# A change to a kernel

A Trainium2 kernel in raw Bass. Each change is traced through the code before it is run; then its result is given, and at the end why.

## The inputs

From the reference program:

~~~python
D_MODEL = 1024
BATCH = 1
SEQ = 256
DEPTH = 1
DEC_BATCH = 1
DEC_SEQ = 64
PAST_LEN = 128
CHUNK = 64
QBLOCK = 128
GLA_HEADS = 4
GLA_DK = D_MODEL // 8
GLA_DV = D_MODEL // 4
GLA_LOW_RANK = 16
GLA_TAU = 16.0
SB_HEADS = 16
SB_DH = D_MODEL // SB_HEADS
N_GROUPS = 4
EXPERTS_PER_GROUP = 8
N_EXPERTS = N_GROUPS * EXPERTS_PER_GROUP
TOP_K_IN_GROUP = 2
EXPERT_FF = D_MODEL // 2
DEEPNORM_ALPHA = (2.0 * DEPTH) ** 0.25
DEEPNORM_BETA = (8.0 * DEPTH) ** -0.25
LN_EPS = 1e-5
GLA_QK = GLA_HEADS * GLA_DK
GLA_V = GLA_HEADS * GLA_DV
SB_W = SB_HEADS * SB_DH
IN_SPLITS = (GLA_QK, GLA_QK, GLA_V, GLA_V, GLA_LOW_RANK, SB_W, SB_W, SB_W, D_MODEL, D_MODEL)
IN_WIDTH = sum(IN_SPLITS)
IN_OFFSETS = tuple(int(o) for o in np.cumsum(IN_SPLITS)[:-1])
kernel_name = "streaming_gla_stickbreak_hmoe"
~~~

The reference program's inputs, by name, type and shape:

~~~text
x_prompt: float32 [1, 256, 1024]
x_sample: float32 [1, 64, 1024]
cache_sb_k: float32 [1, 1, 128, 16, 64]
cache_sb_v: float32 [1, 1, 128, 16, 64]
state_gla: float32 [1, 1, 4, 128, 256]
c_prompt: float32 [1, 1024]
c_sample: float32 [1, 1024]
w_cond: float32 [1, 1024, 6144]
b_cond: float32 [1, 6144]
w_in: float32 [1, 1024, 8208]
w_gla_a2: float32 [1, 16, 512]
b_gla_a: float32 [1, 512]
gla_norm_g: float32 [1, 4, 256]
w_branch_a: float32 [1, 1024, 1024]
w_branch_b: float32 [1, 1024, 1024]
w_out: float32 [1, 1024, 1024]
ln1_g: float32 [1, 1024]
ln1_b: float32 [1, 1024]
w_group: float32 [1, 1024, 4]
b_group: float32 [1, 4]
w_router: float32 [1, 1024, 32]
b_router: float32 [1, 32]
w_exp_gate: float32 [1, 32, 1024, 512]
w_exp_up: float32 [1, 32, 1024, 512]
w_exp_down: float32 [1, 32, 512, 1024]
ln2_g: float32 [1, 1024]
ln2_b: float32 [1, 1024]
~~~

## The kernel

This version passes the check below. Parts that the changes do not touch are left out, as marked.

~~~python
from contextlib import ExitStack
import concourse.bass as bass
from concourse import mybir
F32 = mybir.dt.float32
F32R = mybir.dt.float32r
BF16 = mybir.dt.bfloat16
I32 = mybir.dt.int32
ALU = mybir.AluOpType
ACT = mybir.ActivationFunctionType
AXX = mybir.AxisListType.X
P = 128
D = 1024
KT = D // P
SEQ, DSEQ, PAST = 256, 64, 128
T = SEQ + DSEQ
TR = (128, 128, 64)
TC = (slice(0, 128), slice(128, 256), slice(256, 320))
GH, DK, DV = 4, 128, 256
SH, SD = 16, 64
RANK = 16
NG, EPG = 4, 8
E = NG * EPG
# ... lines 23 to 25 left out
ALPHA = 2.0 ** 0.25
# ... lines 27 to 30 left out
SLOTS = 64
OVER = (2 * T) // SLOTS
ROUNDS = -(-T // SLOTS) - 1
CB = 512
CW = KT * CB
# ... lines 36 to 38 left out
LAST_ORDER = (0, 2, 1)
# ... lines 40 to 46 left out
def projection_groups():
# ... lines 48 to 52 left out
    def cond(c, slot=None):
        chunk("cond", c * CB, slot)
# ... lines 55 to 60 left out
    def project(name, i, matrix, first, engine="act"):
# ... lines 62 to 68 left out
    for n, c in enumerate(COND_ORDER):
# ... lines 70 to 91 left out
    for c in range(2):
        chunk("out", c * CB, OUT_SLOTS[c])
# ... lines 94 to 98 left out
PROJ_BANKS = 3
PROJECTIONS = [n for n, g in enumerate(GROUPS) if g[0] not in EXTRA + ("lra", "out")]
# ... lines 101 to 104 left out
def build(nc, a, out):
    ctx = ExitStack()
    with ctx:
# ... lines 108 to 111 left out
        ident = sb("ident", [P, P])
# ... lines 113 to 119 left out
        slot_iota = sb("slot_iota", [P, 2 * SLOTS])
        iota_i = sb("iota_i", [P, SLOTS], I32)
# ... lines 122 to 127 left out
        x_iota = sb("x_iota", [P, OVER])
# ... lines 129 to 140 left out
        w_lo = [sb(f"w_lo{i}", [P, KT, CB], F32R, s0_) for i in range(DENSE_RING)]
        w_hi = sb("w_hi", [P, KT, CB], F32R, s0_)
# ... lines 143 to 151 left out
        va = sb("va", [P, 3, D], F32, s1)
# ... lines 153 to 161 left out
        out_lo = [sb(f"out_lo{i}", [P, KT, CB], F32R, s1_) for i in range(2)]
        s1_.close()
        h_hi = sb("h_hi", [P, KT, T], F32R, s1)
        on = sb("on", [P, 3, D], F32, s1)
# ... lines 166 to 170 left out
        cv = sb("cv", [P, D], F32, s1)
        s1_ = ExitStack()
        w_lo.append(sb("w_lo2", [P, KT, CB], F32R, s1_))
# ... lines 174 to 179 left out
        vb = sb("vb", [P, 3, D], F32, s1)
# ... lines 181 to 220 left out
        kbtok = sb("kbtok", [P, 3, D], F32, s2)
# ... lines 222 to 230 left out
        x1 = sb("x1", [P, 3, D])
        hf = sb("hf", [P, 3, D])
        x2n = hf
        gf_rows = sb("gf_rows", [P, 2, D])
# ... lines 235 to 249 left out
        pick = sb("pick", [P, OVER])
        plan_i = sb("plan_i", [1, 2 * OVER + 1], I32)
        first_slot = sb("first_slot", [P, OVER])
        onehot = sb("onehot", [P, 3, 2 * SLOTS])
# ... lines 254 to 256 left out
        sidx = [sb(f"sidx{i}", [P, 2], I32) for i in range(6)]
        s4 = ExitStack()
        ln1 = sb("ln1", [P, 2, D], F32, s4)
        s4.close()
        xrow = [sb(f"xrow{i}", [P, CB]) for i in range(3)]
        xg = hf[:, 1, 0:CB].rearrange("p (q c s) -> p q c s", q=4, c=2)
        gs = hf[:, 0, 0:FF]
        xg_first = gf_rows[:, 0, 0:CB].rearrange("p (q c s) -> p q c s", q=4, c=2)
        gs_first = gf_rows[:, 0, CB:CB + FF]
        ystage = [sb(f"ystage{i}", [P, CB]) for i in range(3)]
# ... lines 267 to 272 stand in the diff
        gm_rows = gf_rows
        comb = [ring[3 + t // 2][:, (t % 2) * 2 * D:(t % 2 + 1) * 2 * D] for t in range(3)]
        ln2 = ring[5][:, 0:2 * D].rearrange("p (a d) -> p a d", a=2)
        ybuf = nc.dram_tensor("expert_rows", [4 * T, CB], F32, kind="Internal").ap()
        hbuf = nc.dram_tensor("expert_inputs", [2 * T, CB], F32, kind="Internal").ap()
        bank = [ctx.enter_context(nc.psum_tensor(f"bank{i}", [P, 512], F32)) for i in range(8)]
        names = """const_ready rows_in x_in lra_in misc_in vecs_in x1_in cols_t silu_ready mod_ready xn_ready xn_t xt_ready
            h_dve h_act h_pool hi_ready lo_ready lra_hi lra_lo h_moved ob_hi_ready ob_lo_ready cond_in
            proj_ready taken_act taken_dve xla_ps la_ready b_ps b_ready dec_ready exp_ready pd_ready lev_ps
            lev_taken lev_added kd_ready ke_ready ke_t ket_ready st_ps st_ready qe_ready go_ps go_ready ck_t
            ck_ready z_ready l_ready sp_ready rest_ready w_ready o_ready o_taken kb_t kb_tok on_ready on_t
            wo_hi wo_lo oa_ready oa_hi_ready oa_lo_ready sig_ready m_ready m_hi_ready m_lo_ready norm_ready
# ... lines 285 to 291 stand in the diff
        chunk_in = [sem(f"chunk_in{i}") for i in range(RING + 1)]
        class Chain:
            def __init__(self, eng, s):
                self.eng, self.s, self.n = eng, s, 0
            def add(self, ins):
                self.n += 1
                return ins.then_inc(self.s, 1)
            def done(self):
                self.eng.wait_ge(self.s, self.n)
        def consumed(i):
            return S["proj_ready"], max(n for n, g in enumerate(GROUPS) if g[3] == i) + 1
# ... lines 303 to 308 left out
        def expert_use(s, turn):
            before = sum(c[2] == s for c in DENSE) if s != COND_SLOT else 0
            return 16 * (before + turn + 1)
        USES = [len(range(b, E, 3)) for b in range(3)]
        SRC = {"cond": a["w_cond"][0], "in": a["w_in"][0], "ba": a["w_branch_a"][0], "bb": a["w_branch_b"][0],
               "out": a["w_out"][0]}
        def out_piece(q):
            c, cols_ = q // 4, slice(q % 4 * P, q % 4 * P + P)
# ... lines 317 to 321 left out
        def _(sp):
            def expert_chunk(e, q, slot):
                s = chunk_in[slot]
                dst = ring[slot]
                if q < 2:
                    w = (a["w_exp_gate"], a["w_exp_up"])[q][0]
                    src = w[bass.ds(e, 1)].rearrange("e (p k) n -> p (e k n)", k=KT)
                    sp.dma_start(dst[:, :], src).then_inc(s, 16)
                else:
                    src = a["w_exp_down"][0][bass.ds(e, 1)].rearrange("e (p f) n -> p (e f n)", f=FT)
# ... lines 332 to 345 left out
            for i in sorted(range(ND), key=freed):
# ... lines 347 to 356 left out
                src = SRC[name].rearrange("(k p) n -> p k n", p=P)[:, :, c0:c0 + CB]
# ... lines 358 to 373 left out
            half = CW // 2
            for h, (freed_by, landed) in enumerate(((S["half_ps"], (S["half_in"],) * 2), (S["gu_ps"], chunk_in[0:2]))):
                sp.wait_ge(freed_by, 1)
                for q in range(2):
                    src = (a["w_exp_gate"], a["w_exp_up"])[q][0][3].rearrange("(p k) n -> p (k n)", k=KT)
                    sp.dma_start(ring[q][:, h * half:h * half + half], src[:, h * half:h * half + half])\
# ... lines 380 to 394 left out
            n_over = sp.value_load(plan_i[0:1, 2 * OVER:2 * OVER + 1], min_val=0, max_val=OVER)
            with sp.If(n_over > 0):
                with sp.Fori(0, n_over) as i:
                    e = sp.value_load(plan_i[0:1, bass.ds(i, 1)], min_val=0, max_val=E - 1)
# ... lines 399 to 401 left out
                sp.nop()
            with sp.Else():
                sp.nop()
        @block.gpsimd
        def _(pool):
# ... lines 407 to 411 left out
            ch.add(pool.memset(ident[:, :], 0.0))
# ... lines 413 to 416 left out
            select(ident[:, :], [[-1, P]], 0, 1, 1.0, ALU.not_equal)
            ch.done()
            pool.nop().then_inc(S["const_ready"], 1)
# ... lines 420 to 446 left out
            for c in range(2):
                iota(slot_iota[:, c * SLOTS:(c + 1) * SLOTS], SLOTS, [[1, SLOTS]], -int(FAR), 0)
# ... lines 449 to 455 left out
            ch.add(pool.memset(half_base[0:SLOTS, :], 2.0 * SKIP))
            ch.done()
            ch.add(pool.memset(half_base[SLOTS:P, :], 2.0 * SKIP + 1.0))
            iota(x_iota[:, :], OVER, [[1, OVER]], 0, 0)
            for j in range(ROUNDS):
                ch.done()
                lo, hi = E * j, E * j + E
                ch.add(pool.memset(q_iota[lo:hi, 1:2], float(SLOTS * (j + 1))))
# ... lines 464 to 468 left out
            pool.nop().then_inc(S["const_ready"], 1)
            def rest(upto):
                while rests[0] < min(upto, len(PROJECTIONS)):
                    n = rests[0]
                    slot, c = DENSE[GROUPS[PROJECTIONS[n]][3]][2], slice((n % 4) * P, (n % 4 + 1) * P)
# ... lines 474 to 504 left out
            pool.dma_start(x1[:, 0:2, :], a["x_prompt"][0].rearrange("(t p) d -> p t d", p=P)).then_inc(S["x1_in"], 16)
            pool.dma_start(x1[0:64, 2, :], a["x_sample"][0]).then_inc(S["x1_in"], 16)
# ... lines 507 to 515 left out
            def gather(n, r, b, before):
                pool.wait_ge(S["sidx_ready"], n + 1)
                if before:
                    pool.wait_ge(S["xg_t"], n - 2)
                if not isinstance(n, int):
                    pool.sem_inc(S["pool_passed"], 1)
                pool.indirect_dma_start(out=xrow[b][:, :], out_offset=None, in_=hbuf[:, :],
                                        in_offset=bass.IndirectOffsetOnAxis(ap=sidx[r][:, 1:2], axis=0),
                                        bounds_check=2 * T - 1, oob_is_err=False).then_inc(S[f"gathered{b}"], 16)
            def scatter(n, r, b):
                pool.wait_ge(S["ys_ready"], n + 1)
                if not isinstance(n, int):
                    pool.sem_inc(S["pool_passed"], 1)
                pool.indirect_dma_start(out=ybuf[:, :], out_offset=bass.IndirectOffsetOnAxis(ap=sidx[r][:, 0:1], axis=0),
                                        in_=ystage[b][:, :], in_offset=None, bounds_check=4 * T - 1,
                                        oob_is_err=False).then_inc(S[f"scattered{b}"], 16)
            pool.wait_ge(S["norm_ready"], 3)
            for b in range(1, 3):
                ch.add(pool.memset(xrow[b][:, :], 0.0))
            ch.done()
            pool.wait_ge(S["hf_out"], 48)
            gather(1, 1, 1, False)
            gather(2, 2, 2, False)
            scatter(0, 0, 0)
            with pool.Fori(0, (E - 3) // 6) as it:
                for r in range(1, 7):
                    gather(it * 6 + (r + 2), (r + 2) % 6, (r + 2) % 3, True)
                    scatter(it * 6 + r, r % 6, r % 3)
# ... lines 544 to 572 stand in the diff
            X = nc.scalar
            act.dma_start(xt[:, 0:2, :], a["x_prompt"][0].rearrange("(t p) d -> p t d", p=P)).then_inc(S["x_in"], 16)
            act.dma_start(xt[0:64, 2, :], a["x_sample"][0]).then_inc(S["x_in"], 16)
            act.wait_ge(S["const_ready"], 1)
            act.dma_start(w_lra[:, :, :], a["w_in"][0].rearrange("(k p) n -> p k n", p=P)[:, :, 3072:3088]).then_inc(S["lra_in"], 16)
            act.dma_start(wa2[0:RANK, :], a["w_gla_a2"][0]).then_inc(S["lra_in"], 16)
            act.dma_start(wa2[RANK:RANK + 1, :], a["b_gla_a"]).then_inc(S["lra_in"], 16)
            act.wait_ge(S["cols_t"], 1)
            X.activation(silu_c[:, :, 0:2], bank[7][:, 0:16].rearrange("p (g k) -> p k g", g=2), ACT.Silu).then_inc(S["silu_ready"], 1)
            g = [0]
            def take(name, i):
# ... lines 584 to 587 left out
                if name == "cr":
                    ins = X.activation(crow[:, :], src[:, 0:P], ACT.Copy)
                elif name == "ct":
                    ins = X.activation(mod[:, 4 * i:4 * i + 4, :], src[:, 0:P].rearrange("p (m c) -> p m c", c=32)[:, :, 0:2],
                                       ACT.Copy)
                elif name == "lra":
                    ins = X.activation(lraT[0:RANK, :], src[0:RANK, 0:T], ACT.Copy)
                elif name == "qa":
                    ins = X.activation(qa[:, i, :], src[:, 0:T], ACT.Copy, scale=DK ** -0.5)
                elif name == "qb":
                    ins = X.activation(qb[:, i, :], src[:, 0:T], ACT.Copy, scale=SD ** -0.5)
                elif name == "ka":
                    ins = X.activation(ka[:, i, :], src[:, 0:T], ACT.Copy)
                elif name == "kb":
                    ins = X.activation(kb[:, i, 0:T], src[:, 0:T], ACT.Copy)
                elif name in ("va", "vb"):
                    ins = X.activation(vtmp[i % 2], src[:, 0:T], ACT.Copy)
                elif name in ("vat", "vbt"):
                    dst = va if name == "vat" else vb
                    X.activation(dst[:, 0:2, i * P:i * P + P], src[:, 0:2 * P].rearrange("p (t d) -> p t d", t=2), ACT.Copy)
                    ins = X.activation(dst[0:64, 2, i * P:i * P + P], src[0:64, 2 * P:3 * P], ACT.Copy)
                else:
                    dst = {"ga": ga, "gta": gta, "gtb": gtb}[name]
                    ins = X.activation(dst[:, i, :], src[:, 0:T], ACT.Copy)
                ins.then_inc(S["taken_act"], 1)
# ... lines 613 to 629 left out
            X.activation(w_lra_hi[:, :, :], w_lra[:, :, :], ACT.Copy).then_inc(S["lra_hi"], 1)
            def modulate(k):
                for g_, c in ((0, slice(0, SEQ)), (1, slice(SEQ, T))):
                    ch.add(X.activation(htmp[k][:, c], htmp[k][:, c], ACT.Identity, bias=mod[:, k, g_:g_ + 1],
                                        scale=mod[:, KT + k, g_:g_ + 1]))
                ch.done()
                X.activation(h_hi[:, k, :], htmp[k], ACT.Copy).then_inc(S["h_act"], 1)
# ... lines 637 to 645 left out
            def high(n):
# ... lines 647 to 649 left out
                c = slice((n % 4) * P, (n % 4 + 1) * P)
# ... lines 651 to 654 left out
                X.activation(w_hi[:, :, c], raw[:, :, c], ACT.Copy).then_inc(S["hi_ready"], 1)
# ... lines 656 to 659 left out
            act.dma_start(ck[1][:, :], a["cache_sb_k"][0, 0].rearrange("s h d -> s (h d)")[:, 512:D]).then_inc(S["misc_in"], 16)
# ... lines 661 to 669 left out
            for t in range(3):
                ch.add(X.activation(la[0:TR[t], t, :], la[0:TR[t], t, :], ACT.Exp, scale=-1.0))
# ... lines 672 to 684 left out
            for i, (name, j) in enumerate(second):
# ... lines 686 to 689 left out
                if i == 19:
                    act.wait_ge(S["lev_ps"], LEVELS + 1)
                    for h in range(GH):
                        X.activation(pd[0][:, h, 0:SEQ], bt[:, h, 0:SEQ], ACT.Exp, scale=-1.0, bias=bt[:, h, SEQ - 1:SEQ])
                        X.activation(pd[0][:, h, SEQ:T], bt[:, h, SEQ:T], ACT.Exp, scale=-1.0, bias=bt[:, h, T - 1:T])
# ... lines 695 to 709 left out
            def soft_exp(j):
# ... lines 711 to 716 left out
                for b in ab:
                    ch.add(X.activation(b[:, :], b[:, :], ACT.Exp, scale=-1.0))
# ... lines 719 to 744 left out
            for j in range(KT):
                act.wait_ge(S["o_taken"], j + 1)
                X.activation(ob_hi[:, j, :], obT[:, j, :], ACT.Copy).then_inc(S["ob_hi_ready"], 1)
# ... lines 748 to 753 left out
            for j in range(KT):
# ... lines 755 to 757 left out
                X.activation(oa_hi[:, j, :], ga[:, j, :], ACT.Copy).then_inc(S["oa_hi_ready"], 1)
# ... lines 759 to 761 left out
            def high_out(q):
# ... lines 763 to 765 left out
                X.activation(hi, raw, ACT.Copy).then_inc(S["wo_hi"], 1)
            for j in range(KT):
# ... lines 768 to 774 left out
                X.activation(m_hi[:, j, :], gta[:, j, :], ACT.Copy).then_inc(S["m_hi_ready"], 1)
            high_out(7)
            def modulated(t, c):
                g_, m = t // 2, TR[t]
                act.wait_ge(S["norm_t"], 2 * t + c + 1)
                for j in range(4):
                    k = 4 * c + j
                    last = X.activation(h2T[:, k, TC[t]], bank[NORM_BANKS[t][c]][:, j * P:j * P + m], ACT.Identity,
                                        bias=mod[:, 24 + k, g_:g_ + 1], scale=mod[:, 32 + k, g_:g_ + 1])
                last.then_inc(S["h2_act"], 1)
            def modulated_rows(n):
                t, c = divmod(n, 2)
                act.wait_ge(S["hb_t"], n + 1)
                dst = hf[0:TR[t], t, :].rearrange("r (b p q) -> r p b q", b=2, q=4)[:, 64 * c:64 * c + 64]
                X.activation(dst, bank[ROW_BANKS[n % 3]][0:TR[t], :].rearrange("r (p b q) -> r p b q", b=2, q=4), ACT.Copy)\
                    .then_inc(S["hb_ready"], 1)
                if c:
                    act.wait_ge(S["hb_ready"], n + 1)
                    act.dma_start(hbuf[2 * P * t:2 * P * t + 2 * TR[t], :].rearrange("(p c) d -> p (c d)", c=2),
                                  hf[0:TR[t], t, :]).then_inc(S["hf_out"], 16)
# ... lines 795 to 797 left out
            for n, i in enumerate((0, 3, 1, 4)):
# ... lines 799 to 814 left out
            def silu(n, gs=gs):
                act.wait_ge(S["gu_ps"], n + 1)
                X.activation(gs[SLOTS:P, :], bank[1][0:SLOTS, :], ACT.Silu).then_inc(S["gs_ready"], 1)
            act.wait_ge(S["first_ps"], 1)
            X.activation(xrow[0][:, :], bank[2][:, :], ACT.Copy).then_inc(S["first_in"], 1)
            for n in range(4):
                g_, c = divmod(n, 2)
                for i in range(4):
                    last = X.activation(gate_diag[n][:, i * P:i * P + P], ident[:, :], ACT.Copy,
                                        scale=mod[:, 40 + 4 * c + i, g_:g_ + 1])
                last.then_inc(S["gate_in"], 1)
            act.wait_ge(S["gate_ps"], 1)
            X.activation(gate_base, bank[0][:, :], ACT.Copy).then_inc(S["gate_copied"], 1)
            silu(0, gs_first)
            act.wait_ge(S["hf_out"], 48)
            for e in range(1, 3):
                silu(e)
            with act.Fori(0, (E - 7) // 3) as it:
                for r in range(3, 6):
# ... lines 834 to 842 stand in the diff
            with act.If(n_over > 0):
                with act.Fori(0, n_over) as i:
                    silu(i + E)
                act.nop()
            with act.Else():
                act.nop()
            X.activation(rstd[:, 11:12], mv[:, 11, 1:2], ACT.Sqrt, bias=eps_col[:, 0:1])
            for i, t in enumerate(LAST_ORDER):
                act.wait_ge(S["nrm_sum"], 9 + i)
                deviation(t, 1)
            for i, t in enumerate(LAST_ORDER):
                act.wait_ge(S["fin_ready"], i + 1)
                dst = out["y_prompt"][0][t * P:t * P + P, :] if t < 2 else out["y_sample"][0]
                act.dma_start(dst, x1[0:TR[t], t, :]).then_inc(S["stored"], 16)
            act.wait_ge(S["stored"], 16 * 5)
        @block.tensor
        def _(pe):
# ... lines 860 to 870 left out
            nc.tensor.transpose(bank[7][:, 0:72], rows[0:72, :], ident[0:72, 0:72]).then_inc(S["cols_t"], 1)
# ... lines 872 to 878 left out
            def close(ins):
                g[0] += 1
                ins.then_inc(S["proj_ready"], 1)
# ... lines 882 to 884 left out
            def cond_rows(idle=0):
                b = free_bank()
                for _ in range(idle):
                    mm(b[:, 0:P], ident[:, :], ident[:, :], start=True, stop=True)
                w = chunk()
                for k in range(KT):
                    for m in range(4):
                        last = mm(b[32 * m:32 * m + 32, 0:P], silu_c[:, k, :], w[:, k, m * P:m * P + P], start=(k == 0),
                                  stop=(k == KT - 1), skip_group_check=True)
                close(last)
            def cond_turn():
# ... lines 896 to 898 left out
                close(nc.tensor.transpose(b[:, 0:P], crow[:, :], ident[:, :]))
# ... lines 900 to 903 left out
            def value_turn(name, i):
                pe.wait_ge(S["taken_act"], taken_count(group_index(name[:2], i), "act"))
                b = free_bank()
                for t in range(3):
                    last = nc.tensor.transpose(b[0:TR[t], t * P:t * P + P], vtmp[i % 2][:, TC[t]], ident[:, :])
# ... lines 909 to 913 left out
            for k in range(KT):
                for t in range(2):
                    c = (k % 2) * SEQ + t * P
                    last = nc.tensor.transpose(bank[3 + k // 2][:, c:c + P], xn[:, t, k * P:k * P + P], ident[:, :])
                if k % 2:
                    last.then_inc(S["xn_t"], 1)
            for k in range(KT):
                c = (k % 2) * SEQ + (k // 2) * DSEQ
                last = nc.tensor.transpose(bank[7][:, c:c + DSEQ], xn[0:DSEQ, 2, k * P:k * P + P], ident[0:DSEQ, 0:DSEQ])
# ... lines 923 to 938 left out
            def feat(x_hi, x_lo, ready=None):
# ... lines 940 to 942 left out
                close(three(b[:, 0:T], slice((n % 4) * P, (n % 4 + 1) * P), w_hi, w_lo_of[DENSE[GROUPS[g[0]][3]][2]], x_hi, x_lo,
# ... lines 944 to 947 left out
            close(three(b[0:RANK, 0:T], slice(0, RANK), w_lra_hi, w_lra_lo, h_hi, h_lo1, first=True))
# ... lines 949 to 953 left out
            for t in range(4):
                if t < 3:
                    mm(bank[3 + t][0:TR[t], :], lraT[0:RANK + 1, TC[t]], wa2[0:RANK + 1, :], start=True, stop=True)\
# ... lines 957 to 962 left out
            for h in range(GH):
                b = bank[3 + h]
                hs = slice(h * DK, h * DK + DK)
                mm(b[:, 0:SEQ], la[:, 0, hs], tri_tau[:, :], start=True, stop=False, skip_group_check=True)
                mm(b[:, 128:SEQ], la[:, 1, hs], tri_tau[:, 0:P], start=False, stop=True, skip_group_check=True)
                mm(b[:, SEQ:T], la[0:64, 2, hs], tri_tau[0:64, 0:64], start=False, stop=True, skip_group_check=True)\
# ... lines 969 to 972 left out
            def level(n):
# ... lines 974 to 978 left out
                if n == LEVELS:
                    for h in range(GH):
                        last = mm(bank[6][:, h * P:h * P + P], lhs[:, h, TC[0]], rhs[:, h, TC[1]], start=True, stop=True)
# ... lines 982 to 985 left out
                for h in range(GH):
                    for t in range(2):
                        last = mm(bank[3 + t][:, h * P:h * P + P], lhs[:, h, TC[t]], rhs[:, h, TC[t]], start=True, stop=True)
# ... lines 989 to 1000 left out
            for t in range(3):
                n = TR[t]
                for h in range(GH):
                    last = nc.tensor.transpose(bank[3 + t][0:n, h * P:h * P + P], ke[:, h, TC[t]], ident[:, :])
                last.then_inc(S["ke_t"], 1)
            pe.wait_ge(S["misc_in"], 64)
            for j in range(KT):
                last = nc.tensor.transpose(bank[6 + j // 4][:, (j % 4) * P:(j % 4 + 1) * P],
                                           ck[j // 4][:, (j % 4) * P:(j % 4 + 1) * P], ident[:, :])
# ... lines 1010 to 1012 left out
            for p in range(2):
                b = bank[6 + p]
                for h in (2 * p, 2 * p + 1):
                    c = slice((h % 2) * DV, (h % 2 + 1) * DV)
                    hv = slice(h * DV, h * DV + DV)
# ... lines 1018 to 1020 left out
            for p in range(2):
                b = bank[3 + p]
                for h in (2 * p, 2 * p + 1):
                    c = slice((h % 2) * DV, (h % 2 + 1) * DV)
# ... lines 1025 to 1028 left out
            for n in range(6):
# ... lines 1030 to 1037 left out
                for h in (2 * p, 2 * p + 1):
                    c = slice((h % 2) * DV, (h % 2 + 1) * DV)
                    hv = slice(h * DV, h * DV + DV)
# ... lines 1041 to 1049 left out
            def scores(j):
                heads = [(bank[4 + h % 4], slice(64 * (h % 2), 64 * (h % 2) + 64)) for h in (2 * j, 2 * j + 1)]
# ... lines 1052 to 1055 left out
                for z, r in heads:
                    mm(z[:, :], ident_b[:, :], mask_sb[:, :], start=True, stop=False, skip_group_check=True)
                for z, r in heads:
                    mm(z[:, 0:256], kb[r, j, 0:128], qb[r, j, 0:256], start=False, stop=False, skip_group_check=True)
                for z, r in heads:
                    mm(z[:, 256:384], kb[r, j, 128:256], qb[r, j, 128:256], start=False, stop=False, skip_group_check=True)
                for z, r in heads:
                    mm(z[:, 384:448], ckT[r, j, :], qb[r, j, SEQ:T], start=False, stop=False, skip_group_check=True)
                for z, r in heads:
                    mm(z[:, 448:512], kb[r, j, SEQ:T + 64], qb[r, j, SEQ:T], start=False, stop=True, skip_group_check=True)\
# ... lines 1066 to 1075 left out
            def attend(j):
# ... lines 1077 to 1088 left out
                for r, hd, w in heads:
                    mm(b[r, 256:T], cv[:, hd], w[:, 384:448], start=False, stop=False, skip_group_check=True)
                for r, hd, w in heads:
                    last = mm(b[r, 256:T], vb[:, 2, hd], w[:, 448:512], start=False, stop=True, skip_group_check=True)
# ... lines 1093 to 1108 left out
            def turn_keys(n):
# ... lines 1110 to 1115 left out
                for j in range(4):
                    last = nc.tensor.transpose(b[0:TR[t], j * P:j * P + P], kb[:, 4 * c + j, TC[t]], ident[:, :])
# ... lines 1118 to 1127 left out
            for i in range(KT):
# ... lines 1129 to 1140 left out
                for t in range(3):
                    n = TR[t]
                    last = nc.tensor.transpose(bank[3 + i % 2][:, TC[t]], on[0:n, t, i * P:i * P + P], ident[0:n, 0:n])
# ... lines 1144 to 1148 left out
            for n in range(6):
# ... lines 1150 to 1153 left out
                for k in range(KT):
                    if n == 0:
                        pe.wait_ge(S["m_lo_ready"], k + 1)
                    mm(b, m_hi[:, k, TC[t]], out_hi[c][:, k, :], start=(k == 0), stop=False)
                    mm(b, m_lo[:, k, TC[t]], out_hi[c][:, k, :], start=False, stop=False)
                    last = mm(b, m_hi[:, k, TC[t]], out_lo[c][:, k, :], start=False, stop=(k == KT - 1))
                close(last)
            def turn_modulated(n):
# ... lines 1162 to 1165 left out
                for j in range(4):
                    last = nc.tensor.transpose(b[0:TR[t], j * P:j * P + P], h2T[:, 4 * c + j, TC[t]], ident[:, :])
                last.then_inc(S["hb_t"], 1)
            def turn_norm(t):
# ... lines 1170 to 1173 left out
                for c in range(2):
                    for j in range(4):
                        k = 4 * c + j
                        last = nc.tensor.transpose(bank[NORM_BANKS[t][c]][:, j * P:j * P + m],
                                                   x2n[0:m, t, k * P:k * P + P], ident[0:m, 0:m])
                    last.then_inc(S["norm_t"], 1)
            def logits(t):
                for k in range(KT):
                    last = mm(bank[0][0:TR[t], 40 * t:40 * t + NG + E], h2T[:, k, TC[t]], w_route[:, k, :], start=(k == 0),
                              stop=(k == KT - 1), skip_group_check=True)
# ... lines 1184 to 1202 left out
            def first_rows():
                pe.wait_ge(S["hb_ready"], 6)
                pe.wait_ge(S["onehot_ready"], 1)
                for t in range(3):
                    m = TR[t]
                    for c in range(2):
                        last = mm(bank[2][64 * c:64 * c + 64, :], onehot[0:m, t, 0:SLOTS], hf[0:m, t, c * CB:c * CB + CB],
                                  start=(t == 0), stop=(t == 2), skip_group_check=True)
                last.then_inc(S["first_ps"], 1)
            def index(n):
                pe.wait_ge(S["onehot_ready"], n + 1)
                pe.wait_ge(S["vcol_ready"], n + 1)
                if not isinstance(n, int) or n:
                    pe.wait_ge(S["sidx_ready"], n)
                for t in range(3):
                    m = TR[t]
                    last = mm(bank[5][:, 0:4], onehot[0:m, t, :], vcol[0:m, t, :], start=(t == 0), stop=(t == 2))
                last.then_inc(S["index_ps"], 1)
# ... lines 1221 to 1236 left out
            def turn_rows(n, b, uses):
# ... lines 1238 to 1241 left out
                if not isinstance(n, int):
                    pe.sem_inc(S["pe_passed"], 1)
                quarters = xrow[b][:, :].rearrange("r (p q) -> r q p", q=4)
                for q in range(4):
                    last = nc.tensor.transpose(bank[2][:, q * P:q * P + P], quarters[:, q, :], ident[:, :])
                last.then_inc(S["xg_t"], 1)
            def gate_up(n, s, turn, xg=xg, ks=range(KT)):
                pe.wait_ge(S["xg_ready"], n + 1)
                pe.wait_ge(chunk_in[s], turn(s))
                pe.wait_ge(chunk_in[s + 1], turn(s + 1))
                for k in ks:
                    for q in range(2):
                        last = mm(bank[1][64 * q:64 * q + 64, :], xg[:, k % 4, k // 4, :],
                                  ring[s + q][:, k * FF:k * FF + FF], start=(k == 0), stop=(k == KT - 1),
                                  skip_group_check=True)
                last.then_inc(S["gu_ps" if ks[-1] == KT - 1 else "half_ps"], 1)
            def turn_hidden(n, gs=gs):
                pe.wait_ge(S["hrow_ready"], n + 1)
                if not isinstance(n, int):
                    pe.sem_inc(S["pe_passed"], 1)
                quarters = gs[0:SLOTS, :].rearrange("s (p f) -> s f p", f=FT)
                for f in range(FT):
                    last = nc.tensor.transpose(bank[6][:, f * SLOTS:(f + 1) * SLOTS], quarters[:, f, :],
                                               ident[0:SLOTS, 0:SLOTS])
                last.then_inc(S["he_t"], 1)
            def down(n, s, turn):
                pe.wait_ge(S["he_ready"], n + 1)
                pe.wait_ge(chunk_in[s + 2], turn(s + 2))
                if not isinstance(n, int) or n:
                    pe.wait_ge(S["ys_ready"], n)
                for f in range(FT):
                    for c in range(2):
                        last = mm(bank[3][64 * c:64 * c + 64, :], he[:, f, :],
                                  ring[s + 2][:, f * D + c * CB:f * D + c * CB + CB], start=(f == 0),
                                  stop=(f == FT - 1), skip_group_check=True)
# ... lines 1277 to 1293 left out
            mm(bank[4][:, 64:64 + OVER], q_rep[:, :], pick[:, :], start=True, stop=True)
            mm(bank[4][0:1, 96:96 + OVER], q_iota[:, 0:1], pick[:, :], start=True, stop=True)
            mm(bank[4][0:1, 128:129], flags[:, 0:1], ones[:, 0:1], start=True, stop=True).then_inc(S["plan_ps"], 1)
            pe.wait_ge(S["lg_ready"], 2)
            for g_ in range(2):
                pe.wait_ge(S["gate_in"], 2 * g_ + 2)
                for c in range(2):
                    last = mm(bank[7 * g_][64 * c:64 * c + 64, :], ones[:, 0:64], gate_diag[2 * g_ + c][:, :], start=True,
                              stop=True, skip_group_check=True)
                last.then_inc(S["gate_ps"], 1)
            index(2)
            turn_hidden(0, gs_first)
            turn_rows(1, 1, 16)
            down(0, 0, use_0)
            pe.wait_ge(S["half_in"], 32)
            with pe.Fori(0, (E - 8) // 3) as it:
                for r in range(1, 4):
                    step(it * 3 + r, base(r), lambda s, r=r: it * 16 + expert_use(s, r // 3),
                         (r + 1) % 3, it * 16 + 16 * ((r + 1) // 3 + 1))
            for e in range(1 + (E - 8) // 3 * 3, E - 1):
# ... lines 1314 to 1319 stand in the diff
            n_over = pe.value_load(plan_i[0:1, 2 * OVER:2 * OVER + 1], min_val=0, max_val=OVER)
            with pe.If(n_over > 0):
                with pe.Fori(0, n_over) as i:
                    use = lambda s: i * 16 + expert_use(s, len(range(0, E, 3)))
                    index(i + E)
                    turn_rows(i + E, 0, i * 16 + 16 * (USES[0] + 1))
# ... lines 1326 to 1348 stand in the diff
            V = nc.vector
            ch = Chain(dve, S["dve_chain"])
            def tile_stats(i0, src, n):
                for c in range(2):
                    ch.add(V.bn_stats(stats[0:n, i0, 6 * c:6 * c + 6], src[:, c * 512:c * 512 + 512]))
                ch.done()
                return V.bn_aggr(mv[0:n, i0, :], stats[0:n, i0, :])
            def reciprocal(n, i0, count):
                r, q, h = (a_[:, i0:i0 + count] for a_ in (rstd, newton, half_var))
# ... lines 1358 to 1398 left out
            for j in range(2):
# ... lines 1400 to 1409 left out
                for k in (4 * j, 4 * j + 2):
                    for g_, c in ((0, slice(0, SEQ)), (1, slice(SEQ, T))):
# ... lines 1412 to 1496 left out
            for n in range(6):
# ... lines 1498 to 1501 left out
                for h in range(2):
                    ins = V.bn_stats(stats[0:m, 4 * t + 2 * p + h, 0:6], bank[5 + n % 3][0:m, h * DV:h * DV + DV])
                ins.then_inc(S["go_ready"], 1)
# ... lines 1505 to 1564 left out
            def diagonals(n):
                g_, c = divmod(n, 2)
                V.tensor_tensor(diag[:, :].rearrange("p (j i) -> p j i", j=4), ident[:, :].unsqueeze(1).to_broadcast([P, 4, P]),
# ... lines 1568 to 1605 left out
            for j in range(KT):
                n = g0 + KT + j
                dve.wait_ge(S["proj_ready"], n + 1)
                ins = V.tensor_tensor(gta[:, j, :], bank[n % PROJ_BANKS][:, 0:T], gta[:, j, :], ALU.mult)
                ins.then_inc(S["taken_dve"], 1)
# ... lines 1611 to 1620 left out
            def residual(t, c):
                m, n, h = TR[t], g0 + 2 * KT + 2 * t + c, slice(c * 512, c * 512 + 512)
                dve.wait_ge(S["proj_ready"], n + 1)
                V.tensor_tensor(hf[0:m, t, h], bank[n % PROJ_BANKS][0:m, :], gm_rows[0:m, t // 2, h], ALU.mult)                    .then_inc(S["taken_dve"], 1)
                dve.wait_ge(S["taken_dve"], taken_count(n, "dve"))
                ch.add(V.scalar_tensor_tensor(out=x1[0:m, t, h], in0=x1[0:m, t, h], scalar=ALPHA, in1=hf[0:m, t, h],
                                              op0=ALU.mult, op1=ALU.add))
                ch.done()
                ch.add(V.bn_stats(stats[0:m, t, 6 * c:6 * c + 6], x1[0:m, t, h]))
# ... lines 1630 to 1632 left out
            def affine(t, n, vec):
                m = TR[t]
                v = x1[0:m, t, :]
# ... lines 1636 to 1640 left out
            def mixed(t, n):
# ... lines 1642 to 1644 left out
                tile_stats(3 + t, x1[0:TR[t], t, :], TR[t]).then_inc(S["nrm_sum"], 1)
            def normed(t, n):
                m = TR[t]
                reciprocal(n, 3 + t, 1)
                V.tensor_scalar(x2n[0:m, t, :], x1[0:m, t, :], mv[0:m, 3 + t, 0:1], rstd[0:m, 3 + t:4 + t],
# ... lines 1650 to 1667 left out
            for k in range(4):
                last = V.tensor_scalar(h2T[:, k, TC[2]], bank[NORM_BANKS[2][0]][:, k * P:k * P + TR[2]],
# ... lines 1670 to 1675 left out
            def op(ins):
                ch.add(ins)
# ... lines 1678 to 1708 left out
            def shares(e):
                return V.tensor_copy(vcol[:, :, 2], share_all[:, :, bass.ds(e, 1)].rearrange("p t e -> p (t e)"))
            def one_hots(n, e, shift):
                if not isinstance(n, int) or n:
                    dve.wait_ge(S["index_ps"], n)
                last = V.tensor_copy(vcol[:, :, 0], val[:, :, bass.ds(e, 1)].rearrange("p t e -> p (t e)"))
                if not isinstance(n, int) or n:
                    last = shares(e)
                    last.then_inc(S["vcol_ready"], 1)
                src = pos[:, :, bass.ds(e, 1)].rearrange("p t e -> p (t e)")
# ... lines 1719 to 1723 left out
                for t in range(3):
                    last = V.tensor_scalar(onehot[:, t, :], slot_iota[:, :], pcol[:, t:t + 1], None, ALU.is_equal)
                last.then_inc(S["onehot_ready"], 1)
            def indexed(n, r):
                dve.wait_ge(S["index_ps"], n + 1)
                V.tensor_copy(share[r][:, :], bank[5][:, 2:4])
                V.tensor_scalar(sidx[r][:, :], bank[5][:, 0:2], 2.0, half_base[:, 0:1], ALU.mult, ALU.add)\
                    .then_inc(S["sidx_ready"], 1)
            def rows_out(n, r, b, before):
                dve.wait_ge(S["sidx_ready"], n + 1)
                V.scalar_tensor_tensor(out=gate_slot, in0=gate_step, scalar=share[r][:, 1:2], in1=gate_base, op0=ALU.mult,
                                       op1=ALU.add).then_inc(S["gate_chosen"], 1)
                dve.wait_ge(S["gate_chosen"], n + 1)
                dve.wait_ge(S["down_ps"], n + 1)
                if before is not None:
                    dve.wait_ge(S[f"scattered{b}"], before * 16)
                V.scalar_tensor_tensor(out=ystage[b][:, :], in0=bank[3][:, :], scalar=share[r][:, 0:1], in1=gate_slot,
                                       op0=ALU.mult, op1=ALU.mult).then_inc(S["ys_ready"], 1)
            def gathered(n, xg=xg):
                dve.wait_ge(S["xg_t"], n + 1)
                V.tensor_copy(xg[:, :, :, :].rearrange("p q c s -> p (q c s)"), bank[2][:, :]).then_inc(S["xg_ready"], 1)
            def gated(n, gs=gs):
                dve.wait_ge(S["gs_ready"], n + 1)
                V.tensor_tensor(gs[0:SLOTS, :], gs[SLOTS:P, :], bank[1][SLOTS:P, :], ALU.mult).then_inc(S["hrow_ready"], 1)
            def turned(n):
                dve.wait_ge(S["he_t"], n + 1)
                V.tensor_copy(he[:, :, :].rearrange("p f s -> p (f s)"), bank[6][:, 0:FT * SLOTS]).then_inc(S["he_ready"], 1)
            def step(n, r, b, before, ahead=True):
# ... lines 1752 to 1758 left out
                rows_out(n, (r + 4) % 6, b, before)
# ... lines 1760 to 1769 left out
            shares(0).then_inc(S["vcol_ready"], 1)
# ... lines 1771 to 1785 left out
            op(V.tensor_copy(first_slot[:, :], bank[4][:, 64:64 + OVER]))
            op(V.tensor_copy(plan_i[0:1, 0:OVER], bank[4][0:1, 96:96 + OVER]))
            op(V.memset(plan_i[0:1, OVER:2 * OVER], 0))
            V.tensor_copy(plan_i[0:1, 2 * OVER:2 * OVER + 1], bank[4][0:1, 128:129]).then_inc(S["plan_ready"], 1)
# ... lines 1790 to 1794 left out
            dve.wait_ge(S["gate_copied"], 1)
            dve.wait_ge(S["gate_ps"], 2)
            V.tensor_tensor(gate_step, bank[7][:, :], gate_base, ALU.subtract).then_inc(S["gate_ready"], 1)
            dve.wait_ge(S["gate_ready"], 1)
            dve.wait_ge(S["hf_out"], 48)
            dve.wait_ge(S["first_ps"], 1)
            rows_out(0, 0, 0, None)
            step(1, 3, 1, None)
            step(2, 4, 2, None)
            with dve.Fori(0, (E - 3) // 6) as it:
                for r in range(3, 9):
                    step(it * 6 + r, (r + 2) % 6, r % 3, it * 2 + r // 3)
            for e in range(3 + (E - 3) // 6 * 6, E - 1):
# ... lines 1808 to 1816 stand in the diff
                    one_hots(i + E, e, first_slot[:, bass.ds(i, 1)])
                    indexed(i + E, 0)
                    gathered(i + E)
# ... lines 1820 to 1825 stand in the diff
            def fin_bank(t, c):
                return bank[((0, 4), (5, 2), (7, 6))[t][c]][0:TR[t], :]
            dve.wait_ge(S["vecs_in"], 64)
            for i, t in enumerate(LAST_ORDER):
                m = TR[t]
                dve.wait_ge(S["fin_ps"], i + 1)
                for c in range(2):
                    ch.add(V.bn_stats(stats[0:m, t, 6 * c:6 * c + 6], fin_bank(t, c)))
                ch.done()
                V.bn_aggr(mv[0:m, t, :], stats[0:m, t, :]).then_inc(S["nrm_sum"], 1)
                dve.wait_ge(S["nrm_sum"], 9 + i)
                for c in range(2):
                    h = slice(c * CB, c * CB + CB)
                    ch.add(V.scalar_tensor_tensor(out=x1[0:m, t, h], in0=fin_bank(t, c), scalar=mv[0:m, t, 0:1],
                                                  in1=ln2[0:m, 0, h], op0=ALU.subtract, op1=ALU.mult))
                reciprocal(9 + i, t, 1)
                V.scalar_tensor_tensor(out=x1[0:m, t, :], in0=x1[0:m, t, :], scalar=rstd[0:m, t:t + 1], in1=ln2[0:m, 1, :],
# ... lines 1843 to 1846 left out
_OUTS = [("y_prompt", (1, SEQ, D)), ("y_sample", (1, DSEQ, D)), ("sb_k_prompt", (1, 1, SEQ, SH, SD)),
# ... lines 1848 to 1865 left out
~~~

## The check

Each version is built for the chip and then run in the instruction-level simulator with its race detector on. The run must end, and the outputs must be finite and agree with the reference within bounds. A version can fail by a data race, a semaphore race, a deadlock, NaN or inf, wrong values, a read of memory that it has not written, or a refusal by the build. The simulator fills memory that was never written with NaN and refuses most reads of bytes that still belong to an earlier tile.

## Change 1, to the kernel above

~~~diff
--- before.py
+++ after.py
@@ -267,6 +267,7 @@
         he = sb("he", [P, FT, SLOTS])
         diag = ystage[1]
         gate_slot = hf[:, 2, 0:512]
+        slot_rows = hf[:, 1, CB:CB + T]
         gate_base, gate_step = gf_rows[:, 1, 0:CB], gf_rows[:, 1, CB:2 * CB]
         gate_diag = (ystage[0], ystage[1], ystage[2], gate_step)
         share_all = r32[0]
@@ -285,7 +286,7 @@
             norm_t hf_out gathered0 gathered1 gathered2 sidx_ready h2_dve h2_act lg_ps lg_ready ex_in ex_out rank_in rank_ps rep_in count_ps hb_t hb_ready
             flag_ready xr_ps pick_ready plan_ps plan_ready gfr_in gfr_ps gf_ready onehot_ready
             first_ps first_in half_ps half_in xg_t xg_ready gu_ps gs_ready hrow_ready he_t he_ready down_ps ys_ready scattered0
-            scattered1 scattered2 index_ps gate_in gate_ps gate_copied gate_ready gate_chosen x1_scaled fin_ps comb_in0 comb_in1 comb_in2 vcol_ready
+            scattered1 scattered2 index_ps gate_in gate_ps gate_copied gate_ready gate_chosen slots_ps slots_ready base_ready rebased fin_ps comb_in0 comb_in1 comb_in2 vcol_ready
             pcol_ready fin_ready stored act_chain dve_chain pool_chain gla_stored rstd_ready nrm_sum pe_passed
             pool_passed""".split()
         S = {n: sem(n) for n in names}
@@ -544,29 +545,39 @@
             for n in range(1 + (E - 3) // 6 * 6, E - 2):
                 gather(n + 2, (n + 2) % 6, (n + 2) % 3, True)
                 scatter(n, n % 6, n % 3)
-            scatter(E - 2, (E - 2) % 6, (E - 2) % 3)
+            def combine_in():
+                for t in LAST_ORDER:
+                    n = TR[t]
+                    pool.dma_start(comb[t][0:n, :], ybuf[4 * P * t:4 * P * t + 4 * n, :].rearrange("(p k) d -> p (k d)", k=4))\
+                        .then_inc(S[f"comb_in{t}"], 16)
+            pool.wait_ge(S["xg_t"], E - 2)
+            ch.add(pool.memset(xrow[2][:, :], 0.0))
+            pool.wait_ge(S["sidx_ready"], E)
+            ch.done()
+            pool.indirect_dma_start(out=ybuf[:, :],
+                                    out_offset=bass.IndirectOffsetOnAxis(ap=sidx[(E - 1) % 6][:, 0:1], axis=0),
+                                    in_=xrow[2][:, :], in_offset=None, bounds_check=4 * T - 1,
+                                    oob_is_err=False).then_inc(S[f"scattered{(E - 1) % 3}"], 16)
             pool.wait_ge(S["down_ps"], E - 2)
             pool.dma_start(ln2[:, 0, :], a["ln2_g"][0].partition_broadcast(P)).then_inc(S["vecs_in"], 16)
             pool.dma_start(ln2[:, 1, :], a["ln2_b"][0].partition_broadcast(P)).then_inc(S["vecs_in"], 16)
-            scatter(E - 1, (E - 1) % 6, (E - 1) % 3)
+            scatter(E - 2, (E - 2) % 6, (E - 2) % 3)
+            for b in range(3):
+                pool.wait_ge(S[f"scattered{b}"], 16 * USES[b])
+            combine_in()
             pool.wait_ge(S["plan_ready"], 1)
             n_over = pool.value_load(plan_i[0:1, 2 * OVER:2 * OVER + 1], min_val=0, max_val=OVER)
             with pool.If(n_over > 0):
                 with pool.Fori(0, n_over) as i:
                     gather(i + E, 0, 0, True)
                     scatter(i + E, 0, 0)
-                pool.wait_ge(S["scattered1"], 16 * USES[1])
-                pool.wait_ge(S["scattered2"], 16 * USES[2])
                 pool.wait_ge(S["scattered0"], n_over * 16 + 16 * USES[0])
                 pool.nop()
+                pool.wait_ge(S["base_ready"], 3)
+                combine_in()
+                pool.nop()
             with pool.Else():
-                for b in range(3):
-                    pool.wait_ge(S[f"scattered{b}"], 16 * USES[b])
                 pool.nop()
-            for t in LAST_ORDER:
-                n = TR[t]
-                pool.dma_start(comb[t][0:n, :], ybuf[4 * P * t:4 * P * t + 4 * n, :].rearrange("(p k) d -> p (k d)", k=4))\
-                    .then_inc(S[f"comb_in{t}"], 16)
         @block.scalar
         def _(act):
             ch = Chain(act, S["act_chain"])
@@ -834,9 +845,8 @@
                     silu(it * 3 + r)
             for e in range(3 + (E - 7) // 3 * 3, E - 1):
                 silu(e)
-                if e >= E - 4:
-                    t = e - (E - 4)
-                    X.activation(x1[0:TR[t], t, :], x1[0:TR[t], t, :], ACT.Copy, scale=ALPHA).then_inc(S["x1_scaled"], 1)
+            act.wait_ge(S["slots_ps"], 1)
+            X.activation(slot_rows, bank[7][:, 0:T], ACT.Copy).then_inc(S["slots_ready"], 1)
             silu(E - 1)
             act.wait_ge(S["plan_ready"], 1)
             n_over = act.value_load(plan_i[0:1, 2 * OVER:2 * OVER + 1], min_val=0, max_val=OVER)
@@ -1314,6 +1324,10 @@
                 step(e, base(e), lambda s, e=e: expert_use(s, e // 3), (e + 1) % 3, 16 * ((e + 1) // 3 + 1), e < E - 2)
             last_use = lambda s: expert_use(s, (E - 1) // 3)
             pe.wait_ge(S["plan_ready"], 1)
+            for t in range(3):
+                m = TR[t]
+                last = nc.tensor.transpose(bank[7][:, TC[t]], onehot[0:m, t, :], ident[0:m, 0:m])
+            last.then_inc(S["slots_ps"], 1)
             gate_up(E - 1, base(E - 1), last_use)
             turn_hidden(E - 1)
             down(E - 1, base(E - 1), last_use)
@@ -1326,23 +1340,26 @@
                     gate_up(i + E, 0, use)
                     turn_hidden(i + E)
                     down(i + E, 0, use)
+                pe.wait_ge(S["rebased"], 1)
                 pe.nop()
             with pe.Else():
                 pe.nop()
             def fin_bank(t, c):
                 return bank[((0, 4), (5, 2), (7, 6))[t][c]][0:TR[t], :]
-            pe.wait_ge(S["x1_scaled"], 3)
-            for t in LAST_ORDER:
+            for i, t in enumerate(LAST_ORDER):
                 m = TR[t]
+                pe.wait_ge(S["base_ready"], i + 1)
+                for k in range(2 if i else 1):
+                    for c in range(2):
+                        mm(fin_bank(t, c), ident[0:m, 0:m], comb[t][0:m, k * D + c * CB:k * D + c * CB + CB],
+                           start=(k == 0), stop=False, skip_group_check=True)
+                if i == 0:
+                    pe.wait_ge(S["slots_ready"], 1)
+                    pe.wait_ge(S["ys_ready"], E)
                 for c in range(2):
-                    mm(fin_bank(t, c), ident[0:m, 0:m], x1[0:m, t, c * CB:c * CB + CB], start=True, stop=False)
-            for t in LAST_ORDER:
-                m = TR[t]
-                pe.wait_ge(S[f"comb_in{t}"], 16)
-                for c in range(2):
-                    for k in range(2):
-                        last = mm(fin_bank(t, c), ident[0:m, 0:m], comb[t][0:m, k * D + c * CB:k * D + c * CB + CB],
-                                  start=False, stop=(k == 1))
+                    half = slice(64 * c, 64 * c + 64)
+                    last = mm(fin_bank(t, c), slot_rows[half, TC[t]], ystage[(E - 1) % 3][half, :], start=False, stop=True,
+                              skip_group_check=True)
                 last.then_inc(S["fin_ps"], 1)
         @block.vector
         def _(dve):
@@ -1808,9 +1825,22 @@
                 step(e, (e + 2) % 6, e % 3, e // 3, e < E - 2)
             gated(E - 1)
             turned(E - 1)
+            def rebase(turn):
+                for i, t in enumerate(LAST_ORDER):
+                    m = TR[t]
+                    dve.wait_ge(S[f"comb_in{t}"], 16 * turn)
+                    ins = V.scalar_tensor_tensor(out=comb[t][0:m, 0:D], in0=x1[0:m, t, :], scalar=ALPHA,
+                                                 in1=comb[t][0:m, 0:D], op0=ALU.mult, op1=ALU.add)
+                    if i == 0:
+                        ch.add(ins)
+                        ch.done()
+                        ins = V.tensor_tensor(comb[t][0:m, 0:D], comb[t][0:m, 0:D], comb[t][0:m, D:2 * D], ALU.add)
+                    ins.then_inc(S["base_ready"], 1)
+            rebase(1)
             rows_out(E - 1, (E - 1) % 6, (E - 1) % 3, (E - 1) // 3)
             n_over = dve.value_load(plan_i[0:1, 2 * OVER:2 * OVER + 1], min_val=0, max_val=OVER)
             with dve.If(n_over > 0):
+                dve.wait_ge(S["slots_ps"], 1)
                 with dve.Fori(0, n_over) as i:
                     e = dve.value_load(plan_i[0:1, bass.ds(i, 1)], min_val=0, max_val=E - 1)
                     dve.wait_ge(S["scattered0"], i * 16 + 16 * USES[0])
@@ -1820,6 +1850,9 @@
                     gated(i + E)
                     turned(i + E)
                     rows_out(i + E, 0, 0, i + USES[0])
+                rebase(2)
+                dve.wait_ge(S["base_ready"], 6)
+                dve.sem_inc(S["rebased"], 1)
                 dve.nop()
             with dve.Else():
                 dve.nop()
~~~

### Trace

1. Hunks in order.
 - `slot_rows = hf[:, 1, CB:CB + T]`: a new view, hf row 1, columns 512 to 831.
 - Names: `x1_scaled` goes; `slots_ps`, `slots_ready`, `base_ready`, `rebased` come.
 - Pool: a zero scatter from `xrow[2]` through `sidx[1]` replaces `scatter(E - 1)`; `combine_in` moves before the overflow branch and is repeated inside it.
 - ACT: the x1 scaling goes; bank 7 is copied to `slot_rows`.
 - PE: onehot is transposed into bank 7; the final sums use comb, then `slot_rows` times `ystage[1]`; the overflow branch waits for `rebased`.
 - DVE: `rebase(1)` before `rows_out(E - 1)`, `rebase(2)` in the overflow branch, and a `slots_ps` wait.

2. Zero source. `pool.wait_ge(S["xg_t"], E - 2)` is 30, so the row transposes of experts 0 to 29 are finished. `xrow[2]` serves experts with n%3==2, the last being 29; gather 31 uses `xrow[1]` and overflow uses `xrow[0]`. The memset is chained and `ch.done()` precedes the indirect DMA. The buffer is free and written.

3. Zero scatter indices. `sidx[(31) % 6]` is `sidx[1]`, and `sidx_ready` >= 32 covers `indexed(31)`. Overflow rewrites only `sidx[0]`, after `scattered0` reaches 176, which includes expert 30. The rows written are those of expert 31, so comb reads zeros there and the final matmul supplies the values. Other experts' row numbers differ.

4. Does `scattered1` become ambiguous? `rows_out(31, 1, 1, 10)` waits for 160. Scatter 28 is the tenth increment and the zero scatter the eleventh, issued without any wait for scatter 28. The Trainium skill's DMA page warns that two DMAs in flight on one semaphore can meet a lower count together. Here, though, DVE runs `rebase(1)` first, which waits for `comb_in{t}` >= 16. Pool issues those loads only after `scattered{b}` reaches `16 * USES[b]`: 176, 176, 160, the exact totals. So both DMAs are finished before DVE reaches its 160 wait or writes `ystage[1]`. The call order closes both the semaphore and the ystage question.

5. Cycle check. The loads need scatter 30, which needs `ys_ready` >= 31, given by step(30) before `rebase(1)`. The zero scatter needs `sidx_ready` 32, made by the steps before that. PE's new transposes come after `plan_ready`, ACT waits `slots_ps` before `silu(31)`, and PE reaches `gate_up(31)` after giving it. DVE's `gated(31)` follows that silu. No cycle appears.

6. Where does comb land? `comb[0]` and `comb[1]` are halves of `ring[3]`, and `comb[2]` is in `ring[4]`. `base` is left out. ln2 in `ring[5]` was already loaded after `down_ps` >= 30 with experts 30 and 31 pending, which fits slots 3 to 5 belonging to experts with e%3==2, the last 29. The loads now come after the same wait and after scatter 30. Overflow uses slots 0 to 2. On the printed lines nothing else lands there, though `base` itself is unseen.

7. `slot_rows`. `xg` takes hf row 1 columns 0 to 511, `gs` row 0, `gate_slot` row 2, so 512 to 831 is disjoint. Earlier readers of hf are the hbuf stores (ACT waited `hf_out` 48) and `first_rows` (ACT waited `first_ps`). Free.

8. Transposes. Input `onehot[0:m, t, :]` is [m,128], output `bank[7][:, TC[t]]` is [128,m], 320 columns in all, inside one bank. `index(31)` on the same queue waited for `onehot_ready` 32, so the contents belong to expert 31. The next writer is the overflow `one_hots`, held by `dve.wait_ge(S["slots_ps"], 1)`. Bank 7's previous reader, `gate_step`, precedes every DVE step that PE has since waited on.

9. Arithmetic. `bank[3]` holds slot s, column half c, on partition 64c+s, and `rows_out` scales it into `ystage[1]`. `slot_iota` repeats its 64 values, so `slot_rows` has the same one-hot in both halves. `slot_rows[half, TC[t]]` against `ystage[1][half, :]` is K=64, M=m, N=512, giving exactly the token rows of half c. Unused slots have zero one-hot columns and finite rows. For t=0, DVE folds both comb halves and PE reads k=0 only; for t=2 and t=1, PE reads both. Each bank gets one start, then accumulates, and stops in the last matmul. ALPHA times x1 enters once; x1 is no longer scaled by ACT.

10. Final banks. Fin banks are 0,4 then 7,6 then 5,2. For t=0, bank 0 was read by ACT for `gate_base`, and DVE waited `gate_copied` before giving `base_ready`; bank 4's plan reads are also earlier on DVE. Bank 7 is written after `slots_ready`. Banks 6, 5 and 2 follow `ys_ready` >= 32, behind all their DVE reads. Does a half-row matmul in a bank after a full-row one hit the row-tile hazard? The c=0 and c=1 row tiles go to different banks, and the two partial row tiles never share one. The Trainium skill's collision rule concerns different row tiles of one tiling mode; this is a full tile followed by one half tile on the in-order PE.

11. Operands. `scalar_tensor_tensor` on comb and x1 is all SBUF starting at partition 0. The in-place add for t=0 follows `ch.done()`. ACT reads PSUM and writes SBUF, which is legal. The `mm` body is left out.

12. Overflow path. Pool repeats `combine_in` after `base_ready` >= 3, so DVE has finished with comb, and PE reads comb only after `rebased`. `comb_in` >= 32 counts two ordered increments. Overflow scatters wait `ys_ready` >= 33, after `rebase(1)` had waited for the first reads of ybuf. Ordering holds.

13. Overflow contents. The first `combine_in` runs before the overflow scatters. If some expert holds more than 64 rows, those ybuf rows are unwritten at that read, unless a left-out line fills ybuf. Average load is 640/32 = 20 rows against 64 slots, so `n_over` is expected to be 0. The printed lines do not fix the routing.

14. Removed waits. `x1_scaled` is gone together with its only printed wait. DVE's final writes of x1 follow its own reads in `rebase` through `base_ready` and `fin_ps`. The riskiest access is DVE's write of `ystage[1]` beside the shared `scattered1`, closed by `rebase(1)` standing before `rows_out(31)`. A pass is forecast; the residual risk is routing overflow reading unwritten ybuf rows.

Verdict before the run: it passes the check (chance of passing: 77 in 100).

### Result

The version failed with a data race.

~~~text
PsumBankConflict: PSUM bank conflict (core 0): PE WRITE(bank6) and the earlier PE WRITE(bank6) both use PSUM bank 6, partitions 0-31, and nothing orders them: the earlier instruction is PE instruction #4311 and engine PE is only synchronized with PE instructions through #4303. PSUM collision: two Tensor Engine matmuls from different row tiles (stationary operands at SBUF partitions 0 and 64, tiling mode 64x64) write the same PSUM bank quadrant (partitions 0-63 and 0-63) without ordering. The PE array runs different row tiles of one tiling mode concurrently; on trn2 this is NRT error 1004 (PSUM_COLLISION) at 4 or more fp32 columns per matmul and silently wrong sums at 1-2 columns.
Prior Instruction I-6007 :  PE Matmult out=[dt.float32@bank6_set:[[512, 64], [1, 512]]] in=[dt.float32@ring4_set+1536:[[4096, 64], [1, 512]], dt.float32@ident_set:[[128, 64], [1, 64]]] start_tensor_calc=False stop_tensor_calc=False tile_size=(64, 64) tile_position=(0, 0) 
Current Instruction I-6009 :  PE Matmult out=[dt.float32@bank6_set:[[512, 64], [1, 512]]] in=[dt.float32@ystage1_set+32768:[[512, 64], [1, 512]], dt.float32@hf_set+198400:[[3072, 64], [1, 64]]] start_tensor_calc=False stop_tensor_calc=True tile_size=(64, 64) tile_position=(64, 0)  update:S[fin_ps]++1
~~~

## Trying a fix

The message names two PE writes of bank 6, `fin_bank(2, 1)`. I-6007, the earlier, multiplies `ident[0:m, 0:m]` by `comb[2]` in ring4 with m = 64: K = M = 64, tile position (0, 0). I-6009 multiplies `slot_rows[64:128]` by `ystage[1][64:128]`, tile position (64, 0). Both run in mode 64x64, so they may overlap. Step 10 took every base matmul for a full tile; `TR[2]` is 64. The change's `half` matmul set this off; queue order does not separate row tiles. PE must know that the last base matmul of t = 2 has completed. Its own semaphore wait supplies that and leaves the sums alone. For t = 0 and 1 the base has K = 128, another mode; bank 7 keeps row tile 0 in both.

~~~diff
--- before.py
+++ after.py
@@ -1352,6 +1352,9 @@
                 for k in range(2 if i else 1):
                     for c in range(2):
-                        mm(fin_bank(t, c), ident[0:m, 0:m], comb[t][0:m, k * D + c * CB:k * D + c * CB + CB],
-                           start=(k == 0), stop=False, skip_group_check=True)
+                        last = mm(fin_bank(t, c), ident[0:m, 0:m], comb[t][0:m, k * D + c * CB:k * D + c * CB + CB],
+                                  start=(k == 0), stop=False, skip_group_check=True)
+                if t == 2:
+                    last.then_inc(S["slots_ps"], 1)
+                    pe.wait_ge(S["slots_ps"], 2)
                 if i == 0:
                     pe.wait_ge(S["slots_ready"], 1)
~~~

The last base matmul of t = 2 writes bank 6, and PE now waits for its completion before either slot matmul. `slots_ps` stands at 1 from the transposes, so 2 is exact. The new increment follows PE's `slots_ready` wait, hence the first increment and ACT's wait; in overflow it also follows `rebased`. No semaphore is added and no cycle arises. The risk left is a hidden fault in t = 1 or the DVE tail, which seems small. Chance of passing: 84 in 100.

The patched version deadlocked.

~~~text
DeadlockException: Deadlock detected!
simulate(): machine quiescent with 20 timeline(s) still parked — deadlock:
  core 0 I-1766: parked on SemWait { wait: SyncWait { sync_type: semaphore, id: 235, ant_name: Some("nrm_sum"), wait_mode: sem_ge_imm, wait_value: Some(9), wait_reg: None }, receive_overhead_ns: 8 }
  core 0 I-1768: parked on DeviceAcquire { device: Engine { engine: Activation, component: WAIT_STAGE }, role: OTHER, parts: DeviceParts { mask: 65535, mode: 0 } }
  core 0 I-1770: parked on DeviceAcquire { device: Engine { engine: Activation, component: WAIT_STAGE }, role: OTHER, parts: DeviceParts { mask: 65535, mode: 0 } }
  core 0 I-1772: parked on DeviceAcquire { device: Engine { engine: Activation, component: WAIT_STAGE }, role: OTHER, parts: DeviceParts { mask: 65535, mode: 0 } }
[cut]
~~~

### A second try, on top of the first

The PSUM conflict no longer shows; a second fault that it hid stops the run. ACT is parked on `nrm_sum` >= 9, which DVE's first final `bn_aggr` gives. The message is cut, so DVE's own wait is unseen. Recounted, `Chain.add` counts when the code is built. The change calls `rebase(2)` inside `dve.If(n_over > 0)`, and its i == 0 `ch.add` raises `ch.n` by one. When `n_over` is 0 that instruction never runs, so `dve_chain` stays one short. The first `ch.done()` of the final loop, between `bn_stats` and `bn_aggr`, then waits for ever. Both branches must add the same count: the `Else` owes one increment. There nothing of the chain is pending, since `rebase(1)` already waited. Pool's new branch code adds nothing to its chain.

~~~diff
--- before.py
+++ after.py
@@ -1859,4 +1859,5 @@
                 dve.nop()
             with dve.Else():
+                dve.sem_inc(S["dve_chain"], 1)
                 dve.nop()
             def fin_bank(t, c):
~~~

With `n_over` at 0 the `Else` adds the one missing count, and with overflow `rebase(2)` adds it, so `ch.n` matches `dve_chain` on both paths and the final `ch.done()` returns. DVE then gives `nrm_sum` 9 to ACT. The increment runs on the sequencer, but every earlier chained instruction has been waited for, so it stands for none of them. The final sums and stores have not yet been checked to the end, which leaves some risk. Chance of passing: 84 in 100.

The patched version passed the check.

The run confirms both patches together; the patched version was not run on a chip. The first cures the race, the second the count. The second works only in the `Else`, so the pass shows `n_over` at 0 here: the overflow branch was not exercised. Bank 7's slot matmul needs no wait, so the wait could also stand between the two slot matmuls. All parts of the change stay.

## Why change 1 failed

The deciding rule is on the Trainium skill's PSUM page: two matmuls from different row tiles of one tiling mode may not write one PSUM bank quadrant at the same time, and software must order them. The page measured error 1004 on trn2 for such writes at four or more columns; here there are 512. Whether this exact spacing overlaps was not run.

Before the change, every final matmul for t=2 used `ident[0:m, 0:m]` from partition 0, so each bank saw one row tile.

The second fault has its own rule. A count kept in Python while the kernel is built must match the increments on every path that runs. Before the change, the printed lines of DVE's overflow branch called no `ch.add`, so `ch.n` and `dve_chain` agreed whether or not the branch was taken.

The trace in hindsight. Step 10 raised the right question and closed it with "this is a full tile followed by one half tile on the in-order PE". That holds for m=128 only; `TR = (128, 128, 64)` beside `ident[0:m, 0:m]` shows the exception. "the two partial row tiles never share one" counted only the two `slot_rows` halves. Step 9 had already written "K=64, M=m" without putting in m=64.

In-order PE was no answer either: as the message says, the array runs different row tiles of one mode concurrently.

The deadlock was open to reading as well. Step 12 followed the semaphores of the overflow path, and step 13 expected `n_over` to be 0, but neither asked what `rebase(2)` leaves in `ch.n` when its branch is skipped. Step 5 looked for a cycle; this was a missing increment.

Step 13's risk, loading `ybuf` rows before overflow experts wrote them, was not put to the test, since the runs did not take that branch.

To carry over. When a change lets matmuls with operands at different start partitions write one PSUM bank, work out each one's tile size and row tile for every trip, the short last tile included. Two different row tiles of one mode that write the same bank and quadrant need a completion wait or an explicit drain between them, even on the same engine. When it puts a helper that counts at build time inside a runtime branch, check that the skipped path adds the same count before a later wait uses it.
